# A change to a kernel

A Trainium2 kernel in Tile. Each change is traced through the code before it is run; then its result is given, and at the end why.

## The inputs

From the reference program:

~~~python
D_MODEL = 1024
BATCH = 1
SEQ = 1024
DEPTH = 1
CTX_LEN = 256
GRID_W = 64
N_MIXERS = 3
ALPHA = (2 * DEPTH) ** 0.25
BETA = (8 * DEPTH) ** -0.25
LN_EPS = 1e-6
RMS_EPS = 1e-6
N_MOD = 6
FFN_HIDDEN = -(-8 * D_MODEL // (3 * 256)) * 256
POOL_WINDOWS = (2, 4, 8, 16)
N_POOL_GROUPS = len(POOL_WINDOWS)
POOL_GROUP_DIM = D_MODEL // N_POOL_GROUPS
HGRN_HEAD_DIM = 128
HGRN_HEADS = D_MODEL // HGRN_HEAD_DIM
HGRN_CHUNK = 64
NA_HEAD_DIM = 64
NA_HEADS = D_MODEL // NA_HEAD_DIM
NA_ROWS = 8
NA_COLS = 16
NA_QBLOCK = 16
NA_KBAND = 32
N_POOL_LAYERS = len(range(0, DEPTH, N_MIXERS))
N_HGRN_LAYERS = len(range(1, DEPTH, N_MIXERS))
N_NA_LAYERS = len(range(2, DEPTH, N_MIXERS))
kernel_name = 'hybrid_pool_hgrn2_natten_dit_trunk'
_drawn_inputs = setup_inputs
def setup_inputs(seed: int = 0) -> dict:
    key = jax.random.key(seed)
    ks = jax.random.split(key, 20)
    D = D_MODEL
    F = FFN_HIDDEN
    GD = POOL_GROUP_DIM
    def nrm(k, shape, s):
        return jax.random.normal(k, shape, jnp.float32) * s
    return {
        'x': nrm(ks[0], (BATCH, SEQ, D), 1.0),
        'c': nrm(ks[1], (BATCH, D), 1.0),
        'ctx': nrm(ks[2], (BATCH, CTX_LEN, D), 1.0),
        'c_ctx': nrm(ks[3], (D,), 1.0),
        'mod_w': nrm(ks[4], (DEPTH, D, N_MOD * D), 0.5 * D ** -0.5),
        'mod_b': nrm(ks[5], (DEPTH, N_MOD * D), 0.02),
        'ln_g': 1.0 + nrm(ks[6], (DEPTH, 2, D), 0.02),
        'ln_b': nrm(ks[7], (DEPTH, 2, D), 0.02),
        'ffn_w_in': nrm(ks[8], (DEPTH, D, 2 * F), D ** -0.5),
        'ffn_w_out': nrm(ks[9], (DEPTH, F, D), BETA * F ** -0.5),
        'pool_w': nrm(ks[10], (N_POOL_LAYERS, N_POOL_GROUPS, GD, GD), BETA * GD ** -0.5),
        'pool_scale': 1.0 + nrm(ks[11], (N_POOL_LAYERS, D), 0.02),
        'hgrn_w_in': nrm(ks[12], (N_HGRN_LAYERS, D, 5 * D), D ** -0.5),
        'hgrn_lb_logits': 1.0 + nrm(ks[13], (2, DEPTH, D), 0.02),
        'hgrn_norm_w': 1.0 + nrm(ks[14], (N_HGRN_LAYERS, D), 0.02),
        'hgrn_w_out': nrm(ks[15], (N_HGRN_LAYERS, D, D), BETA * D ** -0.5),
        'na_w_qkv': nrm(ks[16], (N_NA_LAYERS, D, 3 * D), D ** -0.5),
        'na_rpb': nrm(ks[17], (N_NA_LAYERS, NA_HEADS, 2 * NA_ROWS - 1, 2 * NA_COLS - 1), 0.02),
        'na_w_out': nrm(ks[18], (N_NA_LAYERS, D, D), BETA * D ** -0.5),
    }
def setup_inputs(seed=0):
    import zlib
    import numpy as np
    out = dict(_drawn_inputs(seed))
    spreads = {}
    factors = {'mod_b': 4.471, 'pool_scale': 8.0}
    for name, (base, spread) in spreads.items():
        noise = np.random.default_rng([zlib.crc32(name.encode()), seed]).standard_normal(out[name].shape)
        drawn = base * np.exp(spread * noise) if base else spread * noise
        out[name] = __import__('jax').numpy.asarray(drawn.astype(out[name].dtype))
    for name, factor in factors.items():
        out[name] = (out[name] * factor).astype(out[name].dtype)
    return out
~~~

## The kernel

This version passes the check below.

~~~python
from contextlib import ExitStack
import numpy as np
import concourse.bass as bass
import concourse.tile as tile
from concourse import mybir
from concourse._compat import with_exitstack
from concourse.masks import make_identity
F32 = mybir.dt.float32
F32R = mybir.dt.float32r
ACT = mybir.ActivationFunctionType
ALU = mybir.AluOpType
P = 128
D = 1024
T = 1024
F = 2816
KT = D // P
TT = T // P
NF = F // P
HALF = 512
ALPHA = 2.0**0.25
LN_EPS = 1e-6
WINDOWS = (2, 4, 8, 16)
REACH = 8
STAGES = 4
BAND = P + 2 * REACH
SH1, SC1, G1, SH2, SC2, G2 = range(6)
ORDER = ((1, 2, 3, 4), (5, 6, 7, 0))
TAIL_BAND = P + REACH
def pool_constants():
    t = np.arange(T)
    mid = np.zeros((P, 4, BAND), np.float32)
    halo = np.zeros((P, 4, 2, 2 * REACH), np.float32)
    sums = np.zeros((P, 2, 4), np.float32)
    ends = np.zeros((P, 4, TAIL_BAND + P), np.float32)
    for g, w in enumerate(WINDOWS):
        lo, hi = w // 2, w - 1 - w // 2
        start, end = np.clip(t - lo, 0, T), np.clip(t + hi + 1, 0, T)
        m = np.zeros((T, T), np.float64)
        for i in t:
            m[i, start[i] : end[i]] = 1.0 / (end[i] - start[i])
        m -= np.eye(T)
        m = m.astype(np.float32)
        b = 3 * P
        mid[:, g] = m[b - REACH : b + P + REACH, b : b + P].T
        for half in range(2):
            r = 2 * REACH * half
            halo[r : r + REACH, g, half, :REACH] = m[b : b + REACH, b - REACH : b].T
            halo[r + REACH : r + 2 * REACH, g, half, REACH:] = m[b - REACH : b, b : b + REACH].T
        s = m.astype(np.float64).sum(1)
        sums[:, 0, g], sums[:, 1, g] = s[:P], s[T - P :]
        ends[:, g, :TAIL_BAND] = m[T - TAIL_BAND :, T - P :].T
        ends[:, g, TAIL_BAND:] = m[:P, :P].T
    flat = [q.reshape(P, -1) for q in (mid, halo, sums, ends)]
    return np.concatenate(flat, 1)
N_MID, N_HALO, N_SUMS, N_ENDS = 4 * BAND, 4 * 4 * REACH, 8, 4 * (TAIL_BAND + P)
@with_exitstack
def trunk_kernel(ctx: ExitStack, tc: tile.TileContext, x, c, mod_w, mod_b, ln_g, ln_b, ffn_w_in, ffn_w_out,
                 pool_w, pool_scale, consts, out):
    nc = tc.nc
    keep = ctx.enter_context(tc.tile_pool(name="keep", bufs=1))
    ring = ctx.enter_context(tc.tile_pool(name="ring", bufs=1))
    psum = ctx.enter_context(tc.tile_pool(name="psum", bufs=4, space=bass.MemoryType.PSUM))
    dram = ctx.enter_context(tc.tile_pool(name="dram", bufs=1, space=bass.MemoryType.DRAM))
    def slot(tag, name, bufs, dt=F32, shape=(P, 1024)):
        return ring.tile(list(shape), dt, tag=tag, name=name, bufs=bufs)
    def stage(name, shape=(P, 1024)):
        return slot("stg", name, STAGES, F32, shape)
    def row(name, shape=(P, 1024)):
        return slot("row", name, 3, F32, shape)
    def half_row(name):
        return slot("tmp", name, 4, F32, (P, HALF))
    def wh_slot(name, dt=F32R, shape=(P, 4, 256)):
        return slot("wh", name, 6, dt, shape)
    def wl_slot(name, dt=F32R, shape=(P, 4, 256)):
        return slot("wl", name, 6, dt, shape)
    def bank(name, tag="pm"):
        return psum.tile([P, HALF], F32, tag=tag, name=name, bufs=4)
    def small(name, shape, bufs=1, tag=None):
        return keep.tile(list(shape), F32, tag=tag or name, name=name, bufs=bufs)
    def mm3(ps, lh, ll, rh, rl, first, last):
        nc.tensor.matmul(ps, lh, rh, start=first, stop=False)
        nc.tensor.matmul(ps, lh, rl, start=False, stop=False)
        nc.tensor.matmul(ps, ll, rh, start=False, stop=last)
    def split(hi, lo, src):
        nc.scalar.copy(hi, src)
        nc.vector.tensor_tensor(lo, src, hi.bitcast(F32), ALU.subtract)
    plan = []
    def at(when, do, *args):
        plan.append((when, len(plan), do, args))
    def carry_out():
        with tc.manual_schedule():
            for _, _, do, args in sorted(plan, key=lambda p: p[:2]):
                do(*args)
        plan.clear()
    tiles = {}
    staged = []
    def at_staged(until, do, *args):
        free = [t for t, _ in staged[-1:]] + [t for _, t in staged[-STAGES:][:1] if len(staged) >= STAGES]
        when = max(free, default=1.5) + 0.01
        staged.append((when, until))
        at(when, do, *args)
    def load(key, make, src):
        t = tiles[key] = make()
        nc.sync.dma_start(t, src)
    rows = small("rows", (72, P))
    cols = small("cols", (P, 72))
    ident = small("ident", (P, P))
    ones = small("ones", (P, P))
    eps = small("eps", (P, 1))
    s_col = small("s_col", (P, KT))
    cst = small("consts", (P, N_MID + N_HALO + N_SUMS))
    mid = cst[:, :N_MID].rearrange("p (g t) -> p g t", g=4)
    halo_band = cst[:32, N_MID : N_MID + N_HALO].rearrange("p (g h t) -> p g h t", g=4, h=2)
    row_sum = cst[:, N_MID + N_HALO :].rearrange("p (e g) -> p e g", e=2)
    def fill_constants():
        make_identity(nc, ident)
        nc.gpsimd.memset(ones, 1.0)
        nc.gpsimd.memset(eps, LN_EPS)
    def vector_rows(a, b, src):
        nc.sync.dma_start(rows[a:b, :], src.rearrange("(j p) -> j p", p=P))
    def to_columns():
        ps = bank("ps_cols")
        nc.tensor.transpose(ps[:, :72], rows, ident[:72, :72])
        nc.vector.tensor_copy(cols, ps[:, :72])
        nc.scalar.activation(s_col, cols[:, 0:8], ACT.Silu)
    xr = [slot(f"xr{i}", f"x{i}", 1) for i in range(TT)]
    halo = wl_slot("halo", F32, (32, D))
    ends = row("ends", (P, 4, TAIL_BAND + P))
    HALO_ROWS = ((P, 5 * P), (5 * P, P))
    def load_x(i):
        nc.sync.dma_start(xr[i], x[i * P : (i + 1) * P, :])
    def load_halo():
        for half, (before, after) in enumerate(HALO_ROWS):
            r = 2 * REACH * half
            nc.sync.dma_start(halo[r : r + REACH, :], x[before - REACH : before, :])
            nc.sync.dma_start(halo[r + REACH : r + 2 * REACH, :], x[after : after + REACH, :])
    at(0, fill_constants)
    at(0.1, nc.sync.dma_start, cst, consts[:, : N_MID + N_HALO + N_SUMS])
    at(0.2, load_x, 1)
    at(0.3, vector_rows, 0, 8, c[0])
    at(0.4, vector_rows, 8, 56, mod_b)
    at(0.5, vector_rows, 56, 64, ln_g[0])
    at(0.6, vector_rows, 64, 72, ln_b[0])
    at(0.7, load_halo)
    for n, i in enumerate((2, 3, 4, 5, 6, 7, 0)):
        at(0.8 + 0.01 * n, load_x, i)
    at(0.9, nc.sync.dma_start, ends, consts[:, N_MID + N_HALO + N_SUMS :].rearrange("p (g t) -> p g t", g=4))
    at(4, to_columns)
    def half_pair(half, name, dt=F32R, shape=(P, KT, HALF)):
        return [slot(f"h{q}{half}", f"{name}_{q}{half}", 1, dt, shape) for q in "hl"]
    pt = [half_pair(half, "pt") for half in range(2)]
    def pool_spans(half):
        def inner(s, a, b, skip):
            return (s, a, b, lambda g: mid[:, g, skip : skip + b - a])
        if half == 0:
            return [inner(1, 0, P + REACH, REACH), inner(2, P - REACH, 2 * P + REACH, 0),
                    inner(3, 2 * P - REACH, 3 * P + REACH, 0), inner(4, 3 * P - REACH, HALF, 0)]
        return [inner(5, 0, P + REACH, REACH), inner(6, P - REACH, 2 * P + REACH, 0),
                (7, 2 * P - REACH, 3 * P, lambda g: ends[:, g, :TAIL_BAND]),
                (0, 3 * P, HALF, lambda g: ends[:, g, TAIL_BAND:])]
    pt_bank = {}
    def pool_inner(half, ct, n):
        s, a, b, rhs = pool_spans(half)[n]
        if n == 0:
            pt_bank[half, ct] = bank(f"ps_pt{half}_{ct}", "pm" if ct % 2 else "pj")
        nc.tensor.matmul(pt_bank[half, ct][:, a:b], xr[s][:, ct * P : (ct + 1) * P], rhs(ct // 2),
                         start=n == 0, stop=False, skip_group_check=True)
    def pool_outer(half, ct):
        ps = pt_bank[half, ct].rearrange("p (a b) -> p a b", b=REACH)[:, 0 :: HALF // REACH - 1, :]
        nc.tensor.matmul(ps, halo[:, ct * P : (ct + 1) * P],
                         halo_band[:, ct // 2, half, :].rearrange("p (a b) -> p a b", b=REACH),
                         start=False, stop=True, skip_group_check=True)
    def pool_split(half, ct):
        split(pt[half][0][:, ct, :], pt[half][1][:, ct, :], pt_bank.pop((half, ct)))
    for n in range(4):
        for ct in range(KT):
            at(6 + 2 * n + ct * 0.25, pool_inner, 0, ct, n)
    for ct in range(KT):
        at(14 + ct * 0.25, pool_outer, 0, ct)
        at(14.1 + ct * 0.6, pool_split, 0, ct)
        for n in range(4):
            at(16 + ct * 1.2, pool_inner, 1, ct, n)
        at(16 + ct * 1.2, pool_outer, 1, ct)
        at(17 + ct * 1.2, pool_split, 1, ct)
    def accumulate(engine, acc, w, k, first):
        if first:
            engine.tensor_scalar(acc, w, s_col[:, k : k + 1], None, ALU.mult)
        else:
            engine.scalar_tensor_tensor(acc, w, s_col[:, k : k + 1], acc, ALU.mult, ALU.add)
    def mod_start(j, seeded):
        acc = tiles["acc", j] = row(f"acc{j}")
        if seeded:
            nc.gpsimd.memset(acc, 0.0)
            nc.sync.dma_start(acc[0:1, :], mod_b[j * D : (j + 1) * D].rearrange("(o d) -> o d", o=1))
    def mod_add(j, k, first):
        accumulate(nc.vector, tiles["acc", j], tiles.pop(("mw", j, k)), k, first)
    def mod_tile(j, k):
        if j == SC1:
            return (wh_slot, wl_slot)[k % 2](f"mw{j}_{k}", F32, (P, 1024))
        return stage(f"mw{j}_{k}")
    def mod_sum(j, seeded, starts, adds):
        at(starts, mod_start, j, seeded)
        for k in range(KT):
            args = load, ("mw", j, k), lambda k=k: mod_tile(j, k), mod_w[k * P : (k + 1) * P, j * D : (j + 1) * D]
            if j == SC1:
                at(starts + 0.01 * k, *args)
            else:
                at_staged(adds + 1.45 * k, *args)
            at(adds + 1.45 * k, mod_add, j, k, k == 0 and not seeded)
    def bias_col(j):
        return cols[:, 8 + j * KT : 8 + (j + 1) * KT]
    def mod_col(j, plus, dst):
        acc = tiles.pop(("acc", j))
        ps = bank(f"ps_col{j}")
        for n in range(KT):
            nc.tensor.matmul(ps[:, n : n + 1], acc[:, n * P : (n + 1) * P], ones[:, 0:1], start=True, stop=True)
        nc.vector.scalar_tensor_tensor(dst, ps[:, :KT], plus, bias_col(j), ALU.add, ALU.add)
    def over_partitions(acc, name):
        banks = []
        for h in range(2):
            ps = bank(f"ps_{name}_{h}")
            nc.tensor.matmul(ps, ones, acc[:, column_half(h)], start=True, stop=True)
            banks.append(ps)
        return banks
    def column_half(h):
        return slice(h * HALF, (h + 1) * HALF)
    def load_pool_w(j, w):
        tiles["wp", j] = w
        nc.sync.dma_start(w, pool_w[2 * j : 2 * j + 2].rearrange("g (k p) d -> p (g k) d", p=P))
    at(1, lambda: load_pool_w(0, wh_slot("wp0", F32)))
    at(1, lambda: load_pool_w(1, wl_slot("wp1", F32)))
    sc1 = small("sc1", (P, KT))
    mod_sum(SC1, False, 1.2, 21)
    at(32.9, mod_col, SC1, 1.0, sc1)
    wps = [[slot(f"wp{q}{j}", f"wps{q}{j}", 1, F32R, (P, 4, 256)) for j in range(2)] for q in "hl"]
    def scale_pool_w(n):
        j, k = n // 4, n % 4
        w, hi, s = tiles["wp", j][:, k, :], wps[0][j][:, k, :], sc1[:, n : n + 1]
        nc.scalar.activation(hi, w, ACT.Copy, scale=s)
        nc.vector.scalar_tensor_tensor(wps[1][j][:, k, :], w, s, hi.bitcast(F32), ALU.mult, ALU.subtract)
    for n in range(KT):
        at(33 + 0.4 * n, scale_pool_w, n)
    def pooled(half, p, h):
        ps = bank(f"ps_ox{half}_{p}_{h}")
        for g in (2 * h, 2 * h + 1):
            dst = ps[:, (g % 2) * 256 : (g % 2 + 1) * 256]
            for k in range(2):
                lh, ll = (q[:, 2 * g + k, p * P : (p + 1) * P] for q in pt[half])
                rh, rl = (q[h][:, 2 * (g % 2) + k, :] for q in wps)
                mm3(dst, lh, ll, rh, rl, k == 0, k == 1)
        return ps
    def pooled_kept(half, p, h):
        if h == 0:
            tiles["ox", half, p] = (wh_slot, wl_slot)[p % 2](f"ox{half}_{p}", F32, (P, 1024))
        nc.scalar.copy(tiles["ox", half, p][:, column_half(h)], pooled(half, p, h))
    for n, (half, p) in enumerate(((0, 0), (0, 1), (0, 2), (0, 3), (1, 0), (1, 1))):
        for h in range(2):
            at(35 + 2.6 * n + 1.3 * h, pooled_kept, half, p, h)
    g1 = slot("g1", "g1", 1)
    def make_g1():
        for h, ps in enumerate(over_partitions(tiles.pop(("acc", G1)), "g1")):
            nc.vector.tensor_tensor(g1[:, column_half(h)], ps, tiles["psc"][:, column_half(h)], ALU.mult)
    mod_sum(G1, True, 1.4, 36)
    at(36, load, "psc", lambda: row("psc"), pool_scale.partition_broadcast(P))
    at(47.7, make_g1)
    stats, xn_of = {}, {}
    def residual_sum(half, p):
        i = ORDER[half][p]
        z, o = xr[i], tiles["ox", half, p]
        mv = stats[i] = small(f"mv{i}", (P, 6), 4, "mv")
        nc.vector.tensor_tensor(o, o, g1, ALU.mult)
        nc.vector.scalar_tensor_tensor(z, z, ALPHA, o, ALU.mult, ALU.add, accum_out=mv[:, 0:1])
        nc.vector.tensor_scalar(mv[:, 1:2], mv[:, 0:1], -1.0 / D, None, ALU.mult)
    def spread(i, z, dump):
        mv = stats[i]
        nc.scalar.activation(dump, z, ACT.Square, bias=mv[:, 1:2], accum_out=mv[:, 2:3])
        nc.scalar.activation(mv[:, 3:4], mv[:, 2:3], ACT.Sqrt, bias=eps[:, 0:1], scale=1.0 / D)
        nc.vector.reciprocal(mv[:, 4:5], mv[:, 3:4])
    def norm(half, p):
        i = ORDER[half][p]
        z, mv = xr[i], stats[i]
        spread(i, z, tiles.pop(("ox", half, p)))
        nc.vector.tensor_scalar(z, z, mv[:, 1:2], mv[:, 4:5], ALU.add, ALU.mult)
    def keep_rows(half):
        for i in ORDER[half]:
            xn_of[i] = dram.tile([P, D], F32, tag=f"xn{i}", name=f"xn{i}", bufs=1)
            nc.sync.dma_start(xn_of[i], xr[i])
    for p in range(4):
        at(48 + 2.6 * p, residual_sum, 0, p)
        at(50.7 + 2.6 * p, norm, 0, p)
    gain = small("gain", (P, KT))
    shift = small("shift", (P, KT))
    def mod2_add(engine, j, q, k):
        key = ("acc2", j, q)
        if k == 0:
            tiles[key] = small(f"acc2_{j}_{q}", (P, 256), 1, f"acc2_{j}")
        accumulate(engine, tiles[key], tiles["m2", j, q, k // 4][:, k % 4, :], k, k == 0)
    def mod2_whole(q, n, j):
        if n == 0:
            tiles["ps_m2", q] = bank(f"ps_m2_{q}")
        ps = tiles["ps_m2", q]
        for m in range(2):
            for k in range(KT):
                nc.tensor.matmul(ps[:, 2 * n + m : 2 * n + m + 1],
                                 tiles["m2", j, q, k // 4][:, k % 4, m * P : (m + 1) * P], s_col[:, k : k + 1],
                                 start=k == 0, stop=k == KT - 1)
    def mod2_finish(q):
        ps = tiles.pop(("ps_m2", q), None) or bank(f"ps_m2_{q}")
        for n, j in enumerate((SC2, SH2)):
            for m in range(2):
                if ("acc2", j, q) not in tiles:
                    continue
                nc.tensor.matmul(ps[:, 2 * n + m : 2 * n + m + 1], tiles["acc2", j, q][:, m * P : (m + 1) * P],
                                 ones[:, 0:1], start=True, stop=True)
        k2 = slice(2 * q, 2 * q + 2)
        sc, sh = small(f"sc2_{q}", (P, 2), 2, "sc2"), shift[:, k2]
        nc.vector.scalar_tensor_tensor(sc, ps[:, 0:2], 1.0, bias_col(SC2)[:, k2], ALU.add, ALU.add)
        nc.vector.tensor_tensor(gain[:, k2], sc, cols[:, 56:64][:, k2], ALU.mult)
        nc.vector.tensor_tensor(sh, sc, cols[:, 64:72][:, k2], ALU.mult)
        nc.vector.tensor_tensor(sh, sh, ps[:, 2:4], ALU.add)
        nc.vector.tensor_tensor(sh, sh, bias_col(SH2)[:, k2], ALU.add)
    def mod2(q, adds, engines, done):
        for n, j in enumerate((SC2, SH2)):
            col = j * D + q * 256
            for kh in range(2):
                at_staged(adds[n] + 0.4 * (4 * kh + 3), load, ("m2", j, q, kh),
                          lambda j=j, kh=kh: stage(f"m2_{j}_{q}_{kh}", (P, 4, 256)),
                          mod_w[kh * HALF : (kh + 1) * HALF, col : col + 256].rearrange("(k p) n -> p k n", p=P))
            if not engines:
                at(adds[n], mod2_whole, q, n, j)
                continue
            for k in range(KT):
                at(adds[n] + 0.4 * k, mod2_add, engines[n], j, q, k)
        at(done, mod2_finish, q)
    hT = [None, None]
    def start_hidden_in(half):
        hT[half] = half_pair(half, "h")
    def to_hidden_in(half, k):
        ps = bank(f"ps_h{half}_{k}")
        for n, i in enumerate(ORDER[half]):
            nc.tensor.transpose(ps[:, n * P : (n + 1) * P], xr[i][:, k * P : (k + 1) * P], ident)
        h32 = half_row(f"h32_{half}_{k}")
        hi, lo = (q[:, k, :] for q in hT[half])
        nc.scalar.activation(h32, ps, ACT.Identity, bias=shift[:, k : k + 1], scale=gain[:, k : k + 1])
        nc.scalar.copy(hi, h32)
        nc.vector.tensor_tensor(lo, h32, hi.bitcast(F32), ALU.subtract)
    def w_in_load(pair, kh, part):
        col = part * F + pair * 256
        w = tiles["wi", pair, kh, part] = stage(f"wi{pair}_{kh}_{part}", (P, 4, 256))
        nc.sync.dma_start(w, ffn_w_in[kh * HALF : (kh + 1) * HALF, col : col + 256].rearrange(
            "(k p) n -> p k n", p=P))
    def w_in_split(pair, kh, part):
        hi, lo = wh_slot(f"wih{pair}_{kh}_{part}"), wl_slot(f"wil{pair}_{kh}_{part}")
        split(hi, lo, tiles.pop(("wi", pair, kh, part)))
        tiles["w", pair, kh, part] = hi, lo
    def w_in(pair):
        for kh in range(2):
            for part in range(2):
                w_in_load(pair, kh, part)
                w_in_split(pair, kh, part)
    a_of, jobs = {}, {}
    def job_step(pair, half, k):
        if k == 0:
            jobs[pair, half] = {(part, m): bank(f"ps_u{pair}_{half}_{part}_{m}", "pj")
                                for m in range(2) for part in range(2)}
        rh, rl = (q[:, k, :] for q in hT[half])
        for (part, m), ps in jobs[pair, half].items():
            lh, ll = (q[:, k % 4, m * P : (m + 1) * P] for q in tiles["w", pair, k // 4, part])
            mm3(ps, lh, ll, rh, rl, k == 0, k == KT - 1)
    def job_finish(pair, half):
        banks = jobs.pop((pair, half))
        for m in range(2):
            f = 2 * pair + m
            a = half_row(f"a{f}_{half}")
            nc.scalar.activation(a, banks[0, m], ACT.Silu)
            nc.vector.tensor_tensor(a, a, banks[1, m], ALU.mult)
            d = dram.tile([P, HALF], F32, tag=f"a{f}_{half}", name=f"ad{f}_{half}", bufs=1)
            nc.sync.dma_start(d, a)
            a_of[f, half] = d
    def whole_job(pair, half):
        for k in range(KT):
            job_step(pair, half, k)
        job_finish(pair, half)
    def w_in_at(pair, kh, when, step):
        for part in range(2):
            at_staged(when + step * part, w_in_load, pair, kh, part)
            at(when + step * part, w_in_split, pair, kh, part)
    both = (nc.vector, nc.vector)
    mod2(0, (50.5, 52), None, 57)
    w_in_at(0, 0, 56, 1)
    mod2(1, (58.5, 57), both, 63)
    w_in_at(0, 1, 64.6, 1)
    mod2(2, (66, 66), both, 69)
    mod2(3, (72, 72), both, 76)
    at(57, start_hidden_in, 0)
    for k, (seen, used) in enumerate(zip((57.5, 58.8, 63.2, 64.5, 69.2, 71.5, 76.2, 77.5),
                                         (60, 62.6, 65.5, 68.1, 72, 74.6, 79, 81.6))):
        at(seen, to_hidden_in, 0, k)
        at(used, job_step, 0, 0, k)
    at(84.5, job_finish, 0, 0)
    w_in_at(1, 0, 79, 2)
    w_in_at(1, 1, 87, 2)
    for k in range(KT):
        at(85 + 2.6 * k, job_step, 1, 0, k)
    at(106, job_finish, 1, 0)
    for p in range(2):
        at(66.5 + 7 * p, residual_sum, 1, p)
        at(68.5 + 7 * p, norm, 1, p)
    sh1 = small("sh1", (P, KT))
    mod_sum(SH1, False, 62, 86)
    at(98, mod_col, SH1, 0.0, sh1)
    for j in range(2):
        at_staged(99, lambda j=j: load_pool_w(j, stage(f"wpr{j}", (P, 4, 256))))
    def shift_through():
        acc = tiles["acc_v"] = row("acc_v")
        for n in range(KT):
            w, dst, s = tiles["wp", n // 4][:, n % 4, :], acc[:, (n // 2) * 256 : (n // 2 + 1) * 256], sh1[:, n : n + 1]
            if n % 2 == 0:
                nc.vector.tensor_scalar(dst, w, s, None, ALU.mult)
            else:
                nc.vector.scalar_tensor_tensor(dst, w, s, dst, ALU.mult, ALU.add)
    def shift_rows():
        bent = tiles["bent"] = row("bent")
        for h, ps in enumerate(over_partitions(tiles.pop("acc_v"), "v")):
            nc.scalar.copy(bent[:, column_half(h)], ps)
    at(99, shift_through)
    at(103, shift_rows)
    def bent_sum(p):
        i = ORDER[1][p]
        o = tiles["ox", 1, p] = row(f"ox1_{p}")
        for h in range(2):
            ps = pooled(1, p, h)
            for g in (2 * h, 2 * h + 1):
                s = slice(g * 256, (g + 1) * 256)
                nc.vector.scalar_tensor_tensor(o[:, s], tiles["bent"][:, s], row_sum[:, 1 if i else 0, g : g + 1],
                                               ps[:, (g % 2) * 256 : (g % 2 + 1) * 256], ALU.mult, ALU.add)
        residual_sum(1, p)
    for p in range(2, 4):
        at(105 + 5 * (p - 2), bent_sum, p)
        at(109 + 5 * (p - 2), norm, 1, p)
    w_in_at(2, 0, 102, 2)
    w_in_at(2, 1, 110, 2)
    for k in range(KT):
        at(106.1 + 2.6 * k, job_step, 2, 0, k)
    at(127.5, job_finish, 2, 0)
    at(115, start_hidden_in, 1)
    for k in range(KT):
        at(116 + 1.3 * k, to_hidden_in, 1, k)
        at(127.1 + 2.6 * k, job_step, 2, 1, k)
    at(148, job_finish, 2, 1)
    for half in range(2):
        at(62 + 60 * half, keep_rows, half)
    carry_out()
    for pair in (1, 0):
        w_in(pair)
        whole_job(pair, 1)
    for pair in range(3, NF // 2):
        if pair == 8:
            mod_start(G2, True)
            for k in range(KT):
                load(("mw", G2, k), lambda k=k: stage(f"mw{G2}_{k}"), mod_w[k * P : (k + 1) * P, G2 * D : (G2 + 1) * D])
                mod_add(G2, k, False)
            g2 = slot("g1", "g2", 1)
            for h, ps in enumerate(over_partitions(tiles.pop(("acc", G2)), "g2")):
                nc.vector.tensor_copy(g2[:, column_half(h)], ps)
        w_in(pair)
        for half in range(2):
            whole_job(pair, half)
    PLACES = [("xr0", "xr1"), ("xr2", "xr3"), ("xr4", "xr5"), ("xr6", "xr7"), ("wph0", "wpl0"), ("wph1", "wpl1"),
              "h0", "h0", "h0", "h0", "h1", "h1", "h1", "h1",
              ("xr0", "xr1"), ("xr2", "xr3"), ("xr4", "xr5"), ("xr6", "xr7"), ("wph0", "wpl0"), ("wph1", "wpl1"),
              "h0", "h0"]
    RELOADED = ["h1", "h1", "h1", "h1", ("xr0", "xr1"), ("xr2", "xr3"), ("xr4", "xr5"), ("xr6", "xr7"),
                ("wph0", "wpl0"), ("wph1", "wpl1")]
    block = {}
    def w_out(f, place, again=""):
        w = stage(f"wo{f}{again}")
        nc.sync.dma_start(w, ffn_w_out[f * P : (f + 1) * P, :])
        if isinstance(place, str):
            at, tiles = block.get(place, (4, None))
            if at == 4:
                at, tiles = 0, half_pair(int(place[1]), f"wo{f}{again}", F32R, (P, 4, 1024))
            block[place] = (at + 1, tiles)
            hi, lo = (q[:, at, :] for q in tiles)
        else:
            hi, lo = (slot(tag, f"wo{f}{again}_{tag}", 1, F32R) for tag in place)
        split(hi, lo, w)
        return hi, lo
    def hidden(f, half):
        src = half_row(f"ar{f}_{half}")
        nc.sync.dma_start(src, a_of[f, half])
        a = wl_slot(f"as{f}_{half}", F32R, (P, 2, HALF))
        split(a[:, 0, :], a[:, 1, :], src)
        return a
    def out_steps(banks, f_list, a, w, first, last):
        for b, ps in enumerate(banks):
            t, s = slice((b // 2) * P, (b // 2 + 1) * P), column_half(b % 2)
            for f in f_list:
                hi, lo = w[f]
                mm3(ps, a[f][:, 0, t], a[f][:, 1, t], hi[:, s], lo[:, s], first and f == f_list[0],
                    last and f == f_list[-1])
            if last:
                yield b, ps
    def bring_row(name, src):
        r = wh_slot(name, F32, (P, 1024))
        nc.sync.dma_start(r, src.partition_broadcast(P))
        return r
    w_of = {}
    lg1 = lb1 = lg2 = lb2 = None
    def residual(half):
        res = []
        for p, i in enumerate(ORDER[half]):
            z = row(f"res{i}") if p else wh_slot(f"res{i}", F32, (P, 1024))
            nc.sync.dma_start(z, xn_of[i])
            nc.vector.scalar_tensor_tensor(z, z, ALPHA, lg1, ALU.mult, ALU.mult)
            nc.vector.scalar_tensor_tensor(z, lb1, ALPHA, z, ALU.mult, ALU.add)
            res.append(z)
        return res
    for half in range(2):
        order = list(range(NF)) if half == 0 else list(range(10, NF)) + list(range(10))
        head, tail = 2, 5 if half else 4
        cuts = [order[:head]] + [[f] for f in order[head : NF - tail]] + [order[NF - tail :]]
        banks = [bank(f"ps_y{half}_{b}", "pj" if b < 4 else "pm") for b in range(8)]
        a = {}
        res = None
        for n, f_list in enumerate(cuts):
            for f in f_list:
                if half == 0:
                    w_of[f] = w_out(f, PLACES[f])
                elif f < 10:
                    w_of[f] = w_out(f, RELOADED[f], "r")
                a[f] = hidden(f, half)
            if half == 0 and n == 6:
                lg1, lb1 = bring_row("lg1", ln_g[0]), bring_row("lb1", ln_b[0])
                lg2, lb2 = bring_row("lg2", ln_g[1]), bring_row("lb2", ln_b[1])
            if n == len(cuts) - 4:
                res = residual(half)
            for b, ps in out_steps(banks, f_list, a, w_of, n == 0, n == len(cuts) - 1):
                p, h = b // 2, b % 2
                i, z, s = ORDER[half][p], res[p], column_half(h)
                y = half_row(f"y{i}_{h}")
                nc.vector.tensor_tensor(y, ps, g2[:, s], ALU.mult)
                nc.vector.tensor_tensor(z[:, s], z[:, s], y, ALU.add)
                if h == 0:
                    st = small(f"su{i}", (P, 2, 6), 3, "st")
                nc.vector.bn_stats(st[:, h, :], z[:, s])
                if h == 1:
                    mv = small(f"mw{i}", (P, 4), 3, "mv2")
                    nc.vector.bn_aggr(mv[:, 0:2], st)
                    nc.scalar.activation(mv[:, 2:3], mv[:, 1:2], ACT.Sqrt, bias=eps[:, 0:1])
                    nc.vector.reciprocal(mv[:, 3:4], mv[:, 2:3])
                    mu, rstd = mv[:, 0:1], mv[:, 3:4]
                    for s in (column_half(0), column_half(1)):
                        nc.vector.scalar_tensor_tensor(z[:, s], z[:, s], mu, lg2[:, s], ALU.subtract, ALU.mult)
                        nc.vector.scalar_tensor_tensor(z[:, s], z[:, s], rstd, lb2[:, s], ALU.mult, ALU.add)
                        nc.sync.dma_start(out[i * P : (i + 1) * P, s], z[:, s])
def kernel(**inputs):
    import concourse.bacc as bacc
    from concourse.bass_utils import run_bass_kernel_spmd
    nc = bacc.Bacc("TRN2", target_bir_lowering=False, num_devices=1)
    a = {k: np.ascontiguousarray(inputs[k]) for k in
         ("x", "c", "mod_w", "mod_b", "ln_g", "ln_b", "ffn_w_in", "ffn_w_out", "pool_w", "pool_scale")}
    for k in ("x", "mod_w", "mod_b", "ln_g", "ln_b", "ffn_w_in", "ffn_w_out", "pool_w", "pool_scale"):
        a[k] = a[k][0]
    a["consts"] = pool_constants()
    aps = {k: nc.dram_tensor(f"in_{k}", v.shape, mybir.dt.from_np(v.dtype), kind="ExternalInput").ap()
           for k, v in a.items()}
    out = nc.dram_tensor("out_0", (T, D), F32, kind="ExternalOutput").ap()
    with tile.TileContext(nc) as tc:
        trunk_kernel(tc, *aps.values(), out)
    r = run_bass_kernel_spmd(nc, [{f"in_{k}": v for k, v in a.items()}], core_ids=[0])
    return r.results[0]["out_0"].reshape(1, T, D)
~~~

## The check

Each version is built for the chip and then run in the instruction-level simulator with its race detector on. The run must end, and the outputs must be finite and agree with the reference within bounds. A version can fail by a data race, a semaphore race, a deadlock, NaN or inf, wrong values, a read of memory that it has not written, or a refusal by the build. The simulator fills memory that was never written with NaN and refuses most reads of bytes that still belong to an earlier tile. Tile gives a tile its slot at its first write; tiles of one tag take their slots in the order in which the code first writes them, while other ready work may be reordered; a deadlock over slots is found when the kernel is built.

## Change 1, to the kernel above

~~~diff
--- before.py
+++ after.py
@@ -25,13 +25,12 @@
 BAND = P + 2 * REACH
 SH1, SC1, G1, SH2, SC2, G2 = range(6)
 ORDER = ((1, 2, 3, 4), (5, 6, 7, 0))
-TAIL_BAND = P + REACH
 def pool_constants():
     t = np.arange(T)
     mid = np.zeros((P, 4, BAND), np.float32)
     halo = np.zeros((P, 4, 2, 2 * REACH), np.float32)
     sums = np.zeros((P, 2, 4), np.float32)
-    ends = np.zeros((P, 4, TAIL_BAND + P), np.float32)
+    edge = np.zeros((P, 4, 2, REACH), np.float32)
     for g, w in enumerate(WINDOWS):
         lo, hi = w // 2, w - 1 - w // 2
         start, end = np.clip(t - lo, 0, T), np.clip(t + hi + 1, 0, T)
@@ -48,11 +47,10 @@
             halo[r + REACH : r + 2 * REACH, g, half, REACH:] = m[b - REACH : b, b : b + REACH].T
         s = m.astype(np.float64).sum(1)
         sums[:, 0, g], sums[:, 1, g] = s[:P], s[T - P :]
-        ends[:, g, :TAIL_BAND] = m[T - TAIL_BAND :, T - P :].T
-        ends[:, g, TAIL_BAND:] = m[:P, :P].T
-    flat = [q.reshape(P, -1) for q in (mid, halo, sums, ends)]
-    return np.concatenate(flat, 1)
-N_MID, N_HALO, N_SUMS, N_ENDS = 4 * BAND, 4 * 4 * REACH, 8, 4 * (TAIL_BAND + P)
+        edge[:, g, 0] = m[T - REACH :, T - P :].T
+        edge[:, g, 1] = m[:REACH, :P].T
+    return np.concatenate([q.reshape(P, -1) for q in (mid, halo, edge, sums)], 1)
+N_MID, N_HALO, N_EDGE, N_SUMS = 4 * BAND, 4 * 4 * REACH, 4 * 2 * REACH, 8
 @with_exitstack
 def trunk_kernel(ctx: ExitStack, tc: tile.TileContext, x, c, mod_w, mod_b, ln_g, ln_b, ffn_w_in, ffn_w_out,
                  pool_w, pool_scale, consts, out):
@@ -108,14 +106,19 @@
     ones = small("ones", (P, P))
     eps = small("eps", (P, 1))
     s_col = small("s_col", (P, KT))
-    cst = small("consts", (P, N_MID + N_HALO + N_SUMS))
+    s_wide = small("s_wide", (P, P))
+    cst = small("consts", (P, N_MID + N_HALO + N_EDGE + N_SUMS))
     mid = cst[:, :N_MID].rearrange("p (g t) -> p g t", g=4)
     halo_band = cst[:32, N_MID : N_MID + N_HALO].rearrange("p (g h t) -> p g h t", g=4, h=2)
-    row_sum = cst[:, N_MID + N_HALO :].rearrange("p (e g) -> p e g", e=2)
+    edge = cst[:, N_MID + N_HALO : N_MID + N_HALO + N_EDGE].rearrange("p (g e t) -> p g e t", g=4, e=2)
+    row_sum = cst[:, N_MID + N_HALO + N_EDGE :].rearrange("p (e g) -> p e g", e=2)
     def fill_constants():
         make_identity(nc, ident)
         nc.gpsimd.memset(ones, 1.0)
         nc.gpsimd.memset(eps, LN_EPS)
+    def end_band():
+        for at_, src in ((slice(0, P), mid[:, :, :P]), (slice(P, P + REACH), edge[:, :, 0])):
+            nc.gpsimd.tensor_scalar(ends[:, :, at_], src, 1.0, None, ALU.mult)
     def vector_rows(a, b, src):
         nc.sync.dma_start(rows[a:b, :], src.rearrange("(j p) -> j p", p=P))
     def to_columns():
@@ -123,9 +126,11 @@
         nc.tensor.transpose(ps[:, :72], rows, ident[:72, :72])
         nc.vector.tensor_copy(cols, ps[:, :72])
         nc.scalar.activation(s_col, cols[:, 0:8], ACT.Silu)
+        nc.scalar.activation(small("root", (P, 1)), eps, ACT.Sqrt)
+        nc.gpsimd.tensor_scalar(s_wide, ones, s_col[:, KT - 1 : KT], None, ALU.mult)
     xr = [slot(f"xr{i}", f"x{i}", 1) for i in range(TT)]
     halo = wl_slot("halo", F32, (32, D))
-    ends = row("ends", (P, 4, TAIL_BAND + P))
+    ends = row("ends", (P, 4, P + REACH))
     HALO_ROWS = ((P, 5 * P), (5 * P, P))
     def load_x(i):
         nc.sync.dma_start(xr[i], x[i * P : (i + 1) * P, :])
@@ -135,7 +140,8 @@
             nc.sync.dma_start(halo[r : r + REACH, :], x[before - REACH : before, :])
             nc.sync.dma_start(halo[r + REACH : r + 2 * REACH, :], x[after : after + REACH, :])
     at(0, fill_constants)
-    at(0.1, nc.sync.dma_start, cst, consts[:, : N_MID + N_HALO + N_SUMS])
+    at(0.1, nc.sync.dma_start, cst, consts)
+    at(0.15, end_band)
     at(0.2, load_x, 1)
     at(0.3, vector_rows, 0, 8, c[0])
     at(0.4, vector_rows, 8, 56, mod_b)
@@ -144,8 +150,7 @@
     at(0.7, load_halo)
     for n, i in enumerate((2, 3, 4, 5, 6, 7, 0)):
         at(0.8 + 0.01 * n, load_x, i)
-    at(0.9, nc.sync.dma_start, ends, consts[:, N_MID + N_HALO + N_SUMS :].rearrange("p (g t) -> p g t", g=4))
-    at(4, to_columns)
+    at(3.6, to_columns)
     def half_pair(half, name, dt=F32R, shape=(P, KT, HALF)):
         return [slot(f"h{q}{half}", f"{name}_{q}{half}", 1, dt, shape) for q in "hl"]
     pt = [half_pair(half, "pt") for half in range(2)]
@@ -156,8 +161,8 @@
             return [inner(1, 0, P + REACH, REACH), inner(2, P - REACH, 2 * P + REACH, 0),
                     inner(3, 2 * P - REACH, 3 * P + REACH, 0), inner(4, 3 * P - REACH, HALF, 0)]
         return [inner(5, 0, P + REACH, REACH), inner(6, P - REACH, 2 * P + REACH, 0),
-                (7, 2 * P - REACH, 3 * P, lambda g: ends[:, g, :TAIL_BAND]),
-                (0, 3 * P, HALF, lambda g: ends[:, g, TAIL_BAND:])]
+                (7, 2 * P - REACH, 3 * P, lambda g: ends[:, g, :]),
+                (0, 3 * P, 3 * P + REACH, lambda g: edge[:, g, 1, :]), inner(0, 3 * P + REACH, HALF, 2 * REACH)]
     pt_bank = {}
     def pool_inner(half, ct, n):
         s, a, b, rhs = pool_spans(half)[n]
@@ -174,64 +179,69 @@
         split(pt[half][0][:, ct, :], pt[half][1][:, ct, :], pt_bank.pop((half, ct)))
     for n in range(4):
         for ct in range(KT):
-            at(6 + 2 * n + ct * 0.25, pool_inner, 0, ct, n)
+            at(5 + 2 * n + ct * 0.25, pool_inner, 0, ct, n)
     for ct in range(KT):
-        at(14 + ct * 0.25, pool_outer, 0, ct)
-        at(14.1 + ct * 0.6, pool_split, 0, ct)
-        for n in range(4):
-            at(16 + ct * 1.2, pool_inner, 1, ct, n)
-        at(16 + ct * 1.2, pool_outer, 1, ct)
-        at(17 + ct * 1.2, pool_split, 1, ct)
-    def accumulate(engine, acc, w, k, first):
+        at(13 + ct * 0.25, pool_outer, 0, ct)
+        at(13.1 + ct * 0.6, pool_split, 0, ct)
+        for n in range(5):
+            at(14.5 + ct * 1.3, pool_inner, 1, ct, n)
+        at(14.5 + ct * 1.3, pool_outer, 1, ct)
+        at(16 + ct * 1.3, pool_split, 1, ct)
+    def accumulate(acc, w, k, first):
         if first:
-            engine.tensor_scalar(acc, w, s_col[:, k : k + 1], None, ALU.mult)
+            nc.vector.tensor_scalar(acc, w, s_col[:, k : k + 1], None, ALU.mult)
         else:
-            engine.scalar_tensor_tensor(acc, w, s_col[:, k : k + 1], acc, ALU.mult, ALU.add)
+            nc.vector.scalar_tensor_tensor(acc, w, s_col[:, k : k + 1], acc, ALU.mult, ALU.add)
     def mod_start(j, seeded):
         acc = tiles["acc", j] = row(f"acc{j}")
         if seeded:
             nc.gpsimd.memset(acc, 0.0)
             nc.sync.dma_start(acc[0:1, :], mod_b[j * D : (j + 1) * D].rearrange("(o d) -> o d", o=1))
     def mod_add(j, k, first):
-        accumulate(nc.vector, tiles["acc", j], tiles.pop(("mw", j, k)), k, first)
+        accumulate(tiles["acc", j], tiles.pop(("mw", j, k)), k, first)
+    def mod_load(j, k):
+        load(("mw", j, k), lambda: mod_tile(j, k), mod_w[k * P : (k + 1) * P, j * D : (j + 1) * D])
     def mod_tile(j, k):
-        if j == SC1:
-            return (wh_slot, wl_slot)[k % 2](f"mw{j}_{k}", F32, (P, 1024))
+        if j == SC1 or j == G1 and k >= STAGES:
+            return (wh_slot, wl_slot)[(k + (j == SC1)) % 2](f"mw{j}_{k}", F32, (P, 1024))
         return stage(f"mw{j}_{k}")
-    def mod_sum(j, seeded, starts, adds):
+    def mod_sum(j, seeded, starts, loads, adds):
         at(starts, mod_start, j, seeded)
         for k in range(KT):
-            args = load, ("mw", j, k), lambda k=k: mod_tile(j, k), mod_w[k * P : (k + 1) * P, j * D : (j + 1) * D]
-            if j == SC1:
-                at(starts + 0.01 * k, *args)
+            if loads[k] is None:
+                at_staged(adds[k], mod_load, j, k)
             else:
-                at_staged(adds + 1.45 * k, *args)
-            at(adds + 1.45 * k, mod_add, j, k, k == 0 and not seeded)
+                at(loads[k], mod_load, j, k)
+            if k < KT - 1:
+                at(adds[k], mod_add, j, k, k == 0 and not seeded)
     def bias_col(j):
         return cols[:, 8 + j * KT : 8 + (j + 1) * KT]
     def mod_col(j, plus, dst):
-        acc = tiles.pop(("acc", j))
+        acc, last = tiles.pop(("acc", j)), tiles.pop(("mw", j, KT - 1))
         ps = bank(f"ps_col{j}")
-        for n in range(KT):
-            nc.tensor.matmul(ps[:, n : n + 1], acc[:, n * P : (n + 1) * P], ones[:, 0:1], start=True, stop=True)
+        for src, by in ((acc, ones[:, 0:1]), (last, s_col[:, KT - 1 : KT])):
+            for n in range(KT):
+                nc.tensor.matmul(ps[:, n : n + 1], src[:, n * P : (n + 1) * P], by, start=src is acc and n == 0,
+                                 stop=src is last and n == KT - 1, skip_group_check=True)
         nc.vector.scalar_tensor_tensor(dst, ps[:, :KT], plus, bias_col(j), ALU.add, ALU.add)
-    def over_partitions(acc, name):
-        banks = []
-        for h in range(2):
-            ps = bank(f"ps_{name}_{h}")
-            nc.tensor.matmul(ps, ones, acc[:, column_half(h)], start=True, stop=True)
-            banks.append(ps)
+    def over_partitions(pairs, name):
+        banks = [bank(f"ps_{name}_{h}") for h in range(2)]
+        for n, (by, src) in enumerate(pairs):
+            for h, ps in enumerate(banks):
+                nc.tensor.matmul(ps, by, src[:, column_half(h)], start=n == 0, stop=n == len(pairs) - 1)
         return banks
+    def mod_row(j):
+        return over_partitions([(ones, tiles.pop(("acc", j))), (s_wide, tiles.pop(("mw", j, KT - 1)))], f"row{j}")
     def column_half(h):
         return slice(h * HALF, (h + 1) * HALF)
     def load_pool_w(j, w):
         tiles["wp", j] = w
         nc.sync.dma_start(w, pool_w[2 * j : 2 * j + 2].rearrange("g (k p) d -> p (g k) d", p=P))
-    at(1, lambda: load_pool_w(0, wh_slot("wp0", F32)))
-    at(1, lambda: load_pool_w(1, wl_slot("wp1", F32)))
     sc1 = small("sc1", (P, KT))
-    mod_sum(SC1, False, 1.2, 21)
-    at(32.9, mod_col, SC1, 1.0, sc1)
+    mod_sum(SC1, False, 1, [1.1] * KT, [19 + 1.45 * k for k in range(KT)])
+    at(29, mod_col, SC1, 1.0, sc1)
+    at(1.2, lambda: load_pool_w(0, wh_slot("wp0", F32)))
+    at(1.2, lambda: load_pool_w(1, wl_slot("wp1", F32)))
     wps = [[slot(f"wp{q}{j}", f"wps{q}{j}", 1, F32R, (P, 4, 256)) for j in range(2)] for q in "hl"]
     def scale_pool_w(n):
         j, k = n // 4, n % 4
@@ -239,7 +249,7 @@
         nc.scalar.activation(hi, w, ACT.Copy, scale=s)
         nc.vector.scalar_tensor_tensor(wps[1][j][:, k, :], w, s, hi.bitcast(F32), ALU.mult, ALU.subtract)
     for n in range(KT):
-        at(33 + 0.4 * n, scale_pool_w, n)
+        at(31.5 + 0.4 * n, scale_pool_w, n)
     def pooled(half, p, h):
         ps = bank(f"ps_ox{half}_{p}_{h}")
         for g in (2 * h, 2 * h + 1):
@@ -253,48 +263,58 @@
         if h == 0:
             tiles["ox", half, p] = (wh_slot, wl_slot)[p % 2](f"ox{half}_{p}", F32, (P, 1024))
         nc.scalar.copy(tiles["ox", half, p][:, column_half(h)], pooled(half, p, h))
-    for n, (half, p) in enumerate(((0, 0), (0, 1), (0, 2), (0, 3), (1, 0), (1, 1))):
+    for p in range(4):
         for h in range(2):
-            at(35 + 2.6 * n + 1.3 * h, pooled_kept, half, p, h)
+            at(32.5 + 2.6 * p + 1.3 * h, pooled_kept, 0, p, h)
     g1 = slot("g1", "g1", 1)
     def make_g1():
-        for h, ps in enumerate(over_partitions(tiles.pop(("acc", G1)), "g1")):
+        for h, ps in enumerate(mod_row(G1)):
             nc.vector.tensor_tensor(g1[:, column_half(h)], ps, tiles["psc"][:, column_half(h)], ALU.mult)
-    mod_sum(G1, True, 1.4, 36)
-    at(36, load, "psc", lambda: row("psc"), pool_scale.partition_broadcast(P))
-    at(47.7, make_g1)
+    mod_sum(G1, True, 1.3, [None] * STAGES + [34 + 1.5 * k for k in range(KT - STAGES)],
+            [33.3 + 1.45 * k for k in range(KT)])
+    at(40, load, "psc", lambda: row("psc"), pool_scale.partition_broadcast(P))
+    at(44, make_g1)
     stats, xn_of = {}, {}
+    def weigh(engine, half, p):
+        o = tiles["ox", half, p]
+        engine.tensor_tensor(o, o, g1, ALU.mult)
     def residual_sum(half, p):
         i = ORDER[half][p]
-        z, o = xr[i], tiles["ox", half, p]
         mv = stats[i] = small(f"mv{i}", (P, 6), 4, "mv")
-        nc.vector.tensor_tensor(o, o, g1, ALU.mult)
-        nc.vector.scalar_tensor_tensor(z, z, ALPHA, o, ALU.mult, ALU.add, accum_out=mv[:, 0:1])
+        nc.vector.scalar_tensor_tensor(xr[i], xr[i], ALPHA, tiles["ox", half, p], ALU.mult, ALU.add,
+                                       accum_out=mv[:, 0:1])
         nc.vector.tensor_scalar(mv[:, 1:2], mv[:, 0:1], -1.0 / D, None, ALU.mult)
-    def spread(i, z, dump):
+    def spread(half, p):
+        i = ORDER[half][p]
         mv = stats[i]
-        nc.scalar.activation(dump, z, ACT.Square, bias=mv[:, 1:2], accum_out=mv[:, 2:3])
+        nc.scalar.activation(tiles.pop(("ox", half, p)), xr[i], ACT.Square, bias=mv[:, 1:2], accum_out=mv[:, 2:3])
         nc.scalar.activation(mv[:, 3:4], mv[:, 2:3], ACT.Sqrt, bias=eps[:, 0:1], scale=1.0 / D)
-        nc.vector.reciprocal(mv[:, 4:5], mv[:, 3:4])
     def norm(half, p):
         i = ORDER[half][p]
         z, mv = xr[i], stats[i]
-        spread(i, z, tiles.pop(("ox", half, p)))
-        nc.vector.tensor_scalar(z, z, mv[:, 1:2], mv[:, 4:5], ALU.add, ALU.mult)
+        nc.vector.reciprocal(mv[:, 4:5], mv[:, 3:4])
+        if half:
+            nc.vector.tensor_scalar(z, z, mv[:, 1:2], mv[:, 4:5], ALU.add, ALU.mult)
+        else:
+            nc.vector.tensor_tensor(mv[:, 5:6], mv[:, 1:2], mv[:, 4:5], ALU.mult)
+            nc.scalar.activation(z, z, ACT.Identity, bias=mv[:, 5:6], scale=mv[:, 4:5])
     def keep_rows(half):
         for i in ORDER[half]:
             xn_of[i] = dram.tile([P, D], F32, tag=f"xn{i}", name=f"xn{i}", bufs=1)
             nc.sync.dma_start(xn_of[i], xr[i])
-    for p in range(4):
-        at(48 + 2.6 * p, residual_sum, 0, p)
-        at(50.7 + 2.6 * p, norm, 0, p)
+    for p, (weighed, summed, squared, normed) in enumerate(((45.5, 46.7, 48, 50.3), (47.9, 49.1, 50.4, 51.6),
+                                                           (45.4, 50.5, 51.8, 53), (45.4, 51.7, 53.1, 54.5))):
+        at(weighed, weigh, nc.gpsimd if p > 1 else nc.vector, 0, p)
+        at(summed, residual_sum, 0, p)
+        at(squared, spread, 0, p)
+        at(normed, norm, 0, p)
     gain = small("gain", (P, KT))
     shift = small("shift", (P, KT))
-    def mod2_add(engine, j, q, k):
-        key = ("acc2", j, q)
-        if k == 0:
-            tiles[key] = small(f"acc2_{j}_{q}", (P, 256), 1, f"acc2_{j}")
-        accumulate(engine, tiles[key], tiles["m2", j, q, k // 4][:, k % 4, :], k, k == 0)
+    def mod2_add(j, q, k):
+        if j == SC2 and k == 0:
+            both = half_row(f"acc2_{q}")
+            tiles["acc2", SC2, q], tiles["acc2", SH2, q] = both[:, :256], both[:, 256:]
+        accumulate(tiles["acc2", j, q], tiles["m2", j, q, k // 4][:, k % 4, :], k, k == 0)
     def mod2_whole(q, n, j):
         if n == 0:
             tiles["ps_m2", q] = bank(f"ps_m2_{q}")
@@ -319,18 +339,18 @@
         nc.vector.tensor_tensor(sh, sc, cols[:, 64:72][:, k2], ALU.mult)
         nc.vector.tensor_tensor(sh, sh, ps[:, 2:4], ALU.add)
         nc.vector.tensor_tensor(sh, sh, bias_col(SH2)[:, k2], ALU.add)
-    def mod2(q, adds, engines, done):
+    def mod2(q, adds, on_vector, done):
         for n, j in enumerate((SC2, SH2)):
             col = j * D + q * 256
             for kh in range(2):
                 at_staged(adds[n] + 0.4 * (4 * kh + 3), load, ("m2", j, q, kh),
                           lambda j=j, kh=kh: stage(f"m2_{j}_{q}_{kh}", (P, 4, 256)),
                           mod_w[kh * HALF : (kh + 1) * HALF, col : col + 256].rearrange("(k p) n -> p k n", p=P))
-            if not engines:
+            if not on_vector:
                 at(adds[n], mod2_whole, q, n, j)
                 continue
             for k in range(KT):
-                at(adds[n] + 0.4 * k, mod2_add, engines[n], j, q, k)
+                at(adds[n] + 0.4 * k, mod2_add, j, q, k)
         at(done, mod2_finish, q)
     hT = [None, None]
     def start_hidden_in(half):
@@ -385,32 +405,35 @@
         for part in range(2):
             at_staged(when + step * part, w_in_load, pair, kh, part)
             at(when + step * part, w_in_split, pair, kh, part)
-    both = (nc.vector, nc.vector)
-    mod2(0, (50.5, 52), None, 57)
-    w_in_at(0, 0, 56, 1)
-    mod2(1, (58.5, 57), both, 63)
-    w_in_at(0, 1, 64.6, 1)
-    mod2(2, (66, 66), both, 69)
-    mod2(3, (72, 72), both, 76)
-    at(57, start_hidden_in, 0)
-    for k, (seen, used) in enumerate(zip((57.5, 58.8, 63.2, 64.5, 69.2, 71.5, 76.2, 77.5),
-                                         (60, 62.6, 65.5, 68.1, 72, 74.6, 79, 81.6))):
+    mod2(0, (48, 53), False, 57)
+    w_in_at(0, 0, 53.5, 1)
+    mod2(1, (55, 58.5), True, 62)
+    w_in_at(0, 1, 62.2, 1)
+    mod2(2, (64.5, 67.8), True, 71)
+    mod2(3, (71, 74.2), True, 77.5)
+    w_in_at(1, 0, 79, 1)
+    w_in_at(1, 1, 83, 2)
+    at(55, start_hidden_in, 0)
+    for k, (seen, used) in enumerate(zip((57.2, 57.4, 62.5, 63.5, 71.5, 72.5, 78, 79),
+                                         (59, 61.6, 64.3, 66.9, 72.8, 75.5, 79.3, 82))):
         at(seen, to_hidden_in, 0, k)
         at(used, job_step, 0, 0, k)
-    at(84.5, job_finish, 0, 0)
-    w_in_at(1, 0, 79, 2)
-    w_in_at(1, 1, 87, 2)
+    at(84, job_finish, 0, 0)
     for k in range(KT):
-        at(85 + 2.6 * k, job_step, 1, 0, k)
-    at(106, job_finish, 1, 0)
-    for p in range(2):
-        at(66.5 + 7 * p, residual_sum, 1, p)
-        at(68.5 + 7 * p, norm, 1, p)
+        at(84.1 + 2.6 * k, job_step, 1, 0, k)
+    at(105, job_finish, 1, 0)
+    for p, (kept, summed) in enumerate(((69.5, 73), (77.7, 81))):
+        for h in range(2):
+            at(kept, pooled_kept, 1, p, h)
+        at(summed, weigh, nc.vector, 1, p)
+        at(summed, residual_sum, 1, p)
+        at(summed + 1, spread, 1, p)
+        at(summed + 4, norm, 1, p)
     sh1 = small("sh1", (P, KT))
-    mod_sum(SH1, False, 62, 86)
-    at(98, mod_col, SH1, 0.0, sh1)
+    mod_sum(SH1, False, 62, [None] * KT, [85 + 1.45 * k for k in range(KT)])
+    at(96, mod_col, SH1, 0.0, sh1)
     for j in range(2):
-        at_staged(99, lambda j=j: load_pool_w(j, stage(f"wpr{j}", (P, 4, 256))))
+        at_staged(97, lambda j=j: load_pool_w(j, stage(f"wpr{j}", (P, 4, 256))))
     def shift_through():
         acc = tiles["acc_v"] = row("acc_v")
         for n in range(KT):
@@ -421,10 +444,10 @@
                 nc.vector.scalar_tensor_tensor(dst, w, s, dst, ALU.mult, ALU.add)
     def shift_rows():
         bent = tiles["bent"] = row("bent")
-        for h, ps in enumerate(over_partitions(tiles.pop("acc_v"), "v")):
+        for h, ps in enumerate(over_partitions([(ones, tiles.pop("acc_v"))], "v")):
             nc.scalar.copy(bent[:, column_half(h)], ps)
-    at(99, shift_through)
-    at(103, shift_rows)
+    at(97, shift_through)
+    at(100, shift_rows)
     def bent_sum(p):
         i = ORDER[1][p]
         o = tiles["ox", 1, p] = row(f"ox1_{p}")
@@ -434,19 +457,21 @@
                 s = slice(g * 256, (g + 1) * 256)
                 nc.vector.scalar_tensor_tensor(o[:, s], tiles["bent"][:, s], row_sum[:, 1 if i else 0, g : g + 1],
                                                ps[:, (g % 2) * 256 : (g % 2 + 1) * 256], ALU.mult, ALU.add)
+        weigh(nc.vector, 1, p)
         residual_sum(1, p)
     for p in range(2, 4):
-        at(105 + 5 * (p - 2), bent_sum, p)
+        at(101 + 5 * (p - 2), bent_sum, p)
+        at(105 + 5 * (p - 2), spread, 1, p)
         at(109 + 5 * (p - 2), norm, 1, p)
-    w_in_at(2, 0, 102, 2)
-    w_in_at(2, 1, 110, 2)
+    w_in_at(2, 0, 98, 1)
+    w_in_at(2, 1, 108, 2)
     for k in range(KT):
-        at(106.1 + 2.6 * k, job_step, 2, 0, k)
-    at(127.5, job_finish, 2, 0)
+        at(105.1 + 2.6 * k, job_step, 2, 0, k)
+    at(126.5, job_finish, 2, 0)
     at(115, start_hidden_in, 1)
     for k in range(KT):
         at(116 + 1.3 * k, to_hidden_in, 1, k)
-        at(127.1 + 2.6 * k, job_step, 2, 1, k)
+        at(126.6 + 2.6 * k, job_step, 2, 1, k)
     at(148, job_finish, 2, 1)
     for half in range(2):
         at(62 + 60 * half, keep_rows, half)
@@ -458,10 +483,11 @@
         if pair == 8:
             mod_start(G2, True)
             for k in range(KT):
-                load(("mw", G2, k), lambda k=k: stage(f"mw{G2}_{k}"), mod_w[k * P : (k + 1) * P, G2 * D : (G2 + 1) * D])
-                mod_add(G2, k, False)
+                mod_load(G2, k)
+                if k < KT - 1:
+                    mod_add(G2, k, False)
             g2 = slot("g1", "g2", 1)
-            for h, ps in enumerate(over_partitions(tiles.pop(("acc", G2)), "g2")):
+            for h, ps in enumerate(mod_row(G2)):
                 nc.vector.tensor_copy(g2[:, column_half(h)], ps)
         w_in(pair)
         for half in range(2):
~~~

### Trace

1. Hunks in diff order.
   - `ends` constants give way to `edge` (P,4,2,8). `consts` has 576+128+64+8 = 776 columns.
   - `s_wide` and a gpsimd `end_band` are added; `cst` widens; `ends` in tag `row` shrinks to (P,4,136).
   - `to_columns` adds a Sqrt into `root` and fills `s_wide`.
   - Half 1 of the pooling has five spans, with new times and `range(5)`.
   - `mod_sum`, `mod_col` and `over_partitions` take the last k-tile by matmul instead of `mod_add`.
   - SC1 and part of G1 use `wh`/`wl`; pool weights load at 1.2.
   - `weigh`, `spread` and `norm` are separated; half 0 normalises on ScalarE.
   - `acc2` moves to tag `tmp`.
   - Most times for mod2, w_in, SH1 and bent rows change, which changes the times of the `stg` loads. G2 uses `mod_load`/`mod_row`.

2. Constants. For tile 7 the old band was rows T-136..T-1 over columns T-128... The first 128 now come from `mid[:, :, :P]`, rows b-8..b+119 over columns b... The last such row is T-9; its w=16 window ends at T-1 and is unclipped, so the band is identical. The last 8 come from `edge[:, g, 0] = m[T - REACH :, T - P :].T`. For tile 0, rows 0..7 are `edge[:, g, 1]` and rows 8..127 are `mid[:, g, 16:136]`; row 8 starts at 0, unclipped. The values agree. The split order `(mid, halo, edge, sums)` matches the offsets 576, 704 and 768.

3. Who writes `ends` before the read? `end_band` at 0.15 writes [0:128] and [128:136] of each g from `cst`, loaded at 0.1. SBUF operands on GpSimd are legal. Half 1 reads `ends` from 14.5. All 136 columns are covered.

4. PSUM bits in half 1: spans 0..136, 120..264, 248..384, 384..392, 392..512. Only n=0 has `start`. The Trainium skill's PSUM page says such a matmul clears the whole bank's bits, so later spans overwrite fresh columns and add on overlaps; `pool_outer` adds at 0..8 and 504..512. Banks: `pj` for ct=0 in half 1 at 14.5 follows `pool_split` of (0,0) at 13.1; ct=6 at 22.3 follows the fourth freed bank at 16.7. No shortage.

5. `mod_col`: 16 matmuls in one bank, `start` only for acc with n=0. Does column 5 keep its first term? No later start clears it; acc n=5 overwrites a clear bit, and `last` n=5 adds `w.T @ s_col[:, 7:8]`. That equals the dropped eighth `mod_add` after the partition sum. `mod_row`: `s_wide` holds s[p,7] in every column, so `s_wide.T @ last` broadcasts the same term. `s_wide` is written at 3.6 and first used at 44. Each half has its own bank, opened at n=0.

6. Tags `wh`/`wl` early. wl: halo (0.7), mw SC1 0,2,4,6 (1.1), wp1 (1.2) = 6. wh: mw 1,3,5,7 and wp0 = 5. Next wh: ox0_0 (32.5), G1_4 (34), G1_6 (37), ox0_2 (37.7); next wl: ox0_1 (35.1), G1_5 (35.5), G1_7 (38.5), ox0_3 (40.3). SC1 tiles are finished by 29 and halo by 23.6, so slots exist. Later, at 80 wl holds pair 0 kh1 twice, ox1_1 and two of pair 1: 5. Pair 0 kh0 was last read at 66.9. At 83 and 85 pair 0 is finished (82).

7. Tag `row`, 3 slots: ends (0.15), acc G1 (memset, 1.3), acc SC1 (first written 19). psc at 40 takes a slot after ends (23.6) or SC1 (29). Later: acc SH1 85..96, acc_v 97..100, bent 100.., ox1_2 101..105, ox1_3 106..110. At most three live.

8. Tag `stg`, 4 slots, run from `at_staged`. G1 k=0..3 at 1.51..1.54, until 33.3, 34.75, 36.2, 37.65. mod2(0): 33.31, 34.76, 36.21, 37.66, read at 48 and 53. wi0 kh0: 49.21, 50.81. q1: 54.21, 55.81, 55.82, 55.83. wi0 kh1: 56.21, 57.81. q2: 59.71, 61.31, 62.21, 63.21. q3: 65.71, 67.31, 69.01, 70.61. wi1: 72.21, 73.81, 75.41, 77.01. Every load comes before its use and after the release of the fourth tile back.

9. SH1: k=0..7 load at 79.01, 80.01, 83.01, 85.01, 85.02, 86.46, 87.91, 89.36. For k=7 `until` is 95.15, but `if k < KT - 1` leaves it no add; its reader is `at(96, mod_col, SH1, 0.0, sh1)`. Then wpr0 at 90.81, wpr1 at 92.26, wi2 part 0 at 93.71, part 1 at 95.16. At 95.16 the four slots hold SH1_7, wpr0, wpr1 and wi2 part 0. So this load is written in code before the reader that frees its slot.

10. Is that a cycle? The load is on sync; `mod_col` is matmuls on TensorE reading acc SH1 (last add 93.7) and SH1_7 (loaded 89.36), both ahead of the stalled load. Its bank is `pm`, free. TensorE work in front is `job_step` 1,0 up to k=4 (94.5), whose weights were split at 79..85. The part 1 split is at 99, after `mod_col`. Nothing the reader needs sits behind the load on sync, so the load waits for the matmuls and then goes, as long as ready work on other engines may pass it. How strictly `manual_schedule` holds the order across engines is not in the printed lines; only that would turn this into a build-time deadlock.

11. Next stage loads: wi2 kh1 at 97.01 and 97.02, after `shift_through` at 97 reads wpr0 and wpr1. Fine.

12. Tag `tmp`, 4: acc2_1 55..62, acc2_2 64.5..71, acc2_3 from 71, plus h32 tiles that finish at once. SC2's k=0 comes before SH2's in each q (55<58.5, 64.5<67.8, 71<74.2), so the dictionary entries exist. Both halves are written before `mod2_finish`.

13. Half 0 norm. Weigh follows g1 (44): 45.4 on gpsimd, SBUF only, or on vector. For p=3: 45.4, sum 51.7, spread 53.1, norm 54.5; `mv[:, 5:6]` = -mean·rstd and Identity gives (z-mean)·rstd. `ox` is popped only in `spread`. Half 1: kept 69.5, weigh and sum 73, spread 74, norm 77; ties run in plan order. `mv` has four slots, reused from 73 on.

14. Gain and hidden: finishes at 57, 62, 71, 77.5 precede `seen` 57.2, 62.5, 71.5, 78; each `used` follows its `seen`. h0 first writes at 57.2 follow the last `pooled(0, …)` at 41.6; h1 at 116 follows `pooled(1, 3)` at 106. `pj`: jobs finish at 84, 105, 126.5 before 84.1, 105.1, 126.6.

15. Space: s_wide +512 B and cst +256 B, against two acc2 tags of 1024 B gone and `row` falling from 4224 to 4096 B a slot. It shrinks. G2: `mod_load` uses stage, k=7 is read in `mod_row` before `w_in`; no slot is held.

16. Weighing: values, bits and writers close. The riskiest new access is the `stg` load at 95.16 that precedes the release at 96; it closes because the matmuls in `mod_col` depend on nothing behind that load. The forecast is a pass, with a slot deadlock at build as the remaining risk.

Verdict before the run: it passes the check (chance of passing: 72 in 100).

### Result

The version read memory that it had not written, or went out of bounds.

~~~text
RuntimeError: Attempt to read data for sbuf tensor wpsh0_89 (id: 29) accessed memory that's uninitialized
~~~

## Trying a fix

The message reports a read of never-written bytes in `wpsh0`, the tile `wps[0][0]`, which holds the high parts of scaled pool weights for groups 0 and 1. The planned times invert its writer and reader. `scale_pool_w` runs at `31.5 + 0.4 * n`, so n=3 fills index 3 at 32.7. `pooled_kept` for p=0, h=0 runs at 32.5 and reads indices 0 to 3 of that tile. `wpsl0` has the same slip. So has the second pair: h=1 reads at 33.8, while n=6 and n=7 write at 33.9 and 34.3. The change moved pooling from 35 to 32.5, but scaling only from 33 to 31.5. All eight scalings must precede 32.5. Moving them earlier leaves the new pooling and later slot times untouched, and `sc1` is ready from 29.

~~~diff
--- before.py
+++ after.py
@@ -250,5 +250,5 @@
         nc.vector.scalar_tensor_tensor(wps[1][j][:, k, :], w, s, hi.bitcast(F32), ALU.mult, ALU.subtract)
     for n in range(KT):
-        at(31.5 + 0.4 * n, scale_pool_w, n)
+        at(29.6 + 0.4 * n, scale_pool_w, n)
     def pooled(half, p, h):
         ps = bank(f"ps_ox{half}_{p}_{h}")
~~~

Scaling now runs at 29.6 to 32.4: after `mod_col` for `SC1` at 29 and before the first `pooled_kept` at 32.5, so both halves of `wps` are complete when read. No tile or byte is added, and `wp0` and `wp1` are released earlier. The stage load at 95.16 before the reader at 96 remains, but the version reached a read in the simulator, which speaks against a build-time slot deadlock. A numerical or race fault hidden by the early stop is the remaining risk. Chance of passing: 88 in 100.

The patched version passed the check.

The run confirms that the times 29.6 to 32.4 cure the fault and that no second one was hidden; the patched version was not run on a chip. "All eight scalings must precede 32.5" is too strong: trips 4 to 7 feed the reader at 33.8. The patch therefore puts those trips earlier in the written order than needed. No other place shows the slip.

## Why change 1 failed

`carry_out` sorts by time, and a read sorted ahead of its only writer has no earlier write to wait for. This rule comes from that sort and from the message. Before the change the times themselves protected the lines: the writers ended at 34.2 and 35.8, the readers began at 35 and 36.3. A chip would be harmed too (not run): the matmuls would multiply whatever SBUF held, spoiling part of `ox0_0`.

The trace in hindsight. No step set `scale_pool_w` against the first `pooled_kept` calls. Step 6 wrote "ox0_0 (32.5)" but used the number only to count slots. Step 14 compared producer and consumer times for the hidden tiles (`seen`, `used`) and left out the scaled pool weights; its "last `pooled(0, …)` at 41.6" is right but concerns the other end of that loop. Step 16's "values, bits and writers close" is therefore false.

Eight writer times and two reader times, all printed, were enough to show it. The other counts of slots and stage loads recompute correctly.

The slot deadlock left open in steps 10 and 16 is no fault: the patched version keeps those lines and passes.

To carry over. When a change moves times in a schedule sorted by number, list for each reader the times of the writes whose values it takes, slice by slice, and see that the last of them sorts before that reader (at equal times the order of the `at` calls decides), since a read sorted ahead of its first write has nothing to wait for.
